# A change to a kernel

A Trainium2 kernel in Tile. Each change is traced through the code before it is run; then its result is given, and at the end why.

## The inputs

From the reference program:

~~~python
D_MODEL = 1024
BATCH = 1
SEQ = 1024
DEPTH = 1
CHUNK = 64
N_MIXERS = 2
EXPAND = 2
D_INNER = EXPAND * D_MODEL
SC_WIDTH = 3
SSD_HEAD_DIM = 64
SSD_HEADS = D_INNER // SSD_HEAD_DIM
SSD_GROUPS = 8
SSD_HPG = SSD_HEADS // SSD_GROUPS
SSD_STATE = 128
SSD_CONV = 4
SSD_XBC = D_INNER + 2 * SSD_GROUPS * SSD_STATE
SSD_IN = D_INNER + SSD_XBC + SSD_HEADS
N_SC_LAYERS = (DEPTH + N_MIXERS - 1) // N_MIXERS
N_SSD_LAYERS = DEPTH // N_MIXERS
EPS = 1e-6
kernel_name = "hybrid_shortconv_ssd_sandwich"
_drawn_inputs = setup_inputs
def setup_inputs(seed: int = 0) -> dict:
    key = jax.random.key(seed)
    ks = jax.random.split(key, 16)
    f32 = jnp.float32
    x = jax.random.normal(ks[0], (BATCH, SEQ, D_MODEL), f32)
    pre_norm = 1.0 + 0.02 * jax.random.normal(ks[1], (DEPTH, D_MODEL), f32)
    post_norm = 1.0 + 0.02 * jax.random.normal(ks[2], (DEPTH, D_MODEL), f32)
    sc_w_in = jax.random.normal(ks[3], (N_SC_LAYERS, D_MODEL, 4 * D_INNER), f32) * D_MODEL ** -0.5
    sc_conv_w = jax.random.normal(ks[4], (N_SC_LAYERS, SC_WIDTH, D_INNER), f32) * SC_WIDTH ** -0.5
    sc_w_out = jax.random.normal(ks[5], (N_SC_LAYERS, D_INNER, D_MODEL), f32) * D_INNER ** -0.5
    ssd_w_in = jax.random.normal(ks[6], (N_SSD_LAYERS, D_MODEL, SSD_IN), f32) * D_MODEL ** -0.5
    ssd_conv_w = jax.random.normal(ks[7], (N_SSD_LAYERS, SSD_CONV, SSD_XBC), f32) * SSD_CONV ** -0.5
    ssd_conv_b = 0.01 * jax.random.normal(ks[8], (N_SSD_LAYERS, SSD_XBC), f32)
    dt0 = jnp.exp(jax.random.uniform(ks[9], (N_SSD_LAYERS, SSD_HEADS), f32,
                                     math.log(1e-3), math.log(1e-1)))
    ssd_dt_bias = dt0 + jnp.log(-jnp.expm1(-dt0))
    ssd_a_log = jnp.log(jax.random.uniform(ks[10], (N_SSD_LAYERS, SSD_HEADS), f32, 1.0, 16.0))
    ssd_d_skip = 1.0 + 0.1 * jax.random.normal(ks[11], (N_SSD_LAYERS, SSD_HEADS), f32)
    ssd_norm = 1.0 + 0.02 * jax.random.normal(ks[12], (N_SSD_LAYERS, D_INNER), f32)
    ssd_w_out = jax.random.normal(ks[13], (N_SSD_LAYERS, D_INNER, D_MODEL), f32) * D_INNER ** -0.5
    return {"x": x, "pre_norm": pre_norm, "post_norm": post_norm,
            "sc_w_in": sc_w_in, "sc_conv_w": sc_conv_w, "sc_w_out": sc_w_out,
            "ssd_w_in": ssd_w_in, "ssd_conv_w": ssd_conv_w, "ssd_conv_b": ssd_conv_b,
            "ssd_dt_bias": ssd_dt_bias, "ssd_a_log": ssd_a_log, "ssd_d_skip": ssd_d_skip,
            "ssd_norm": ssd_norm, "ssd_w_out": ssd_w_out}
def setup_inputs(seed=0):
    import zlib
    import numpy as np
    out = dict(_drawn_inputs(seed))
    spreads = {}
    factors = {}
    for name, (base, spread) in spreads.items():
        noise = np.random.default_rng([zlib.crc32(name.encode()), seed]).standard_normal(out[name].shape)
        drawn = base * np.exp(spread * noise) if base else spread * noise
        out[name] = __import__('jax').numpy.asarray(drawn.astype(out[name].dtype))
    for name, factor in factors.items():
        out[name] = (out[name] * factor).astype(out[name].dtype)
    return out
~~~

## The kernel

This version passes the check below. Parts that the changes do not touch are left out, as marked.

~~~python
import heapq
from contextlib import ExitStack
import numpy as np
import concourse.bass as bass
import concourse.tile as tile
from concourse import mybir
from concourse.masks import make_identity
from concourse._compat import with_exitstack
F32 = mybir.dt.float32
F32R = mybir.dt.float32r
BF16 = mybir.dt.bfloat16
AF = mybir.ActivationFunctionType
ALU = mybir.AluOpType
EPS = 1e-6
WARM = 14
PAGES = 32
# ... lines 17 to 22 stand in the diff
    5, 6, 31, 29, 30, 28, 23, 0, 10, 11, 27, 26, 7, 4, 29, 31, 15, 16, 13, 3, 21, 22, 1, 20, 26, 27, 25, 30, 4, 7,
)
PLAN = {
# ... lines 26 to 42 left out
    "boost": {
# ... lines 44 to 77 left out
        5448: 1.19, 5450: -0.03, 5505: -0.12, 5571: 1.09, 5572: -1.26, 5601: 0.19, 5611: 0.27, 5679: -0.21,
        5749: -0.7, 5760: -1.44, 5769: 0.06, 5848: 0.14, 5925: -0.34, 5937: -1.08, 5990: -0.34, 6034: -0.07,
        6035: 2.55, 6087: 1.04, 6179: -0.46, 6188: -0.35, 6189: 1.07, 6228: -0.69, 6330: 0.39, 6433: -0.09,
# ... lines 81 to 87 stand in the diff
        self.tile, self.steps, self.ids, self.dtype = tile, steps, ids, dtype
    @property
    def shape(self):
        return (self.tile.parts, *self.ids.shape[1:])
    def _with(self, step, ids, dtype=None):
        return View(self.tile, self.steps + (step,), ids, dtype or self.dtype)
    def __getitem__(self, at):
        at = at if isinstance(at, tuple) else (at,)
        return self._with(("__getitem__", (at,), {}), self.ids[(slice(None), *at[1:])])
    def bitcast(self, dtype):
        ids = self.ids
        if dtype == BF16:
            ids = np.repeat(ids, 2, axis=-1)
        return self._with(("bitcast", (dtype,), {}), ids, dtype)
# ... lines 102 to 105 left out
    def rearrange(self, pattern, **sizes):
# ... lines 107 to 128 left out
        ids = self.ids.reshape([size[s] for s in flat_left])
        ids = ids.transpose([flat_left.index(s) for g in groups(right) for s in g])
        ids = ids.reshape([int(np.prod([size[s] for s in g])) for g in groups(right)])
        return self._with(("rearrange", (pattern,), sizes), ids)
    def real(self):
        out = self.tile.get()
        for name, args, kw in self.steps:
            if name == "__getitem__":
                at = args[0]
# ... lines 138 to 141 left out
class Tile(View):
    __slots__ = ("pool", "args", "kw", "made", "parts", "writes", "reads", "left", "space", "key", "read", "summed", "n", "slot")
    def __init__(self, pool, shape, dtype, kw):
        ids = np.arange(int(np.prod(shape[1:]))).reshape(1, *shape[1:])
        super().__init__(self, (), ids, dtype)
        self.pool, self.args, self.kw, self.made, self.parts = pool, (shape, dtype), kw, None, shape[0]
        self.writes, self.reads, self.left, self.read, self.summed = [], [], 0, False, False
        self.space, self.key = pool.space, (pool, kw["tag"])
        pool.plan.made += 1
        self.n = pool.plan.made
        self.slot = None
    def get(self):
        if self.made is None:
            kw = self.kw
            if kw["tag"] == "pg":
                kw = dict(kw, tag=f"pg{self.slot}", bufs=1)
            self.made = self.pool.pool.tile(list(self.args[0]), self.args[1], **kw)
        return self.made
class Pool:
    def __init__(self, plan, pool, bufs, space):
        self.plan, self.pool, self.bufs, self.space, self.gate, self.users = plan, pool, bufs, space, None, []
    def tile(self, shape, dtype, **kw):
        t = Tile(self, list(shape), dtype, kw)
        self.plan.room.setdefault(t.key, kw.get("bufs", self.bufs))
        if not self.plan.recording:
            if kw["tag"] == "pg":
                t.slot = self.plan.slots.pop(0)
            t.get()
            self.plan.taken.setdefault(t.key, []).append(t)
        return t
class Op:
    __slots__ = ("lock", "order", "base", "move", "others", "lead", "est", "engine", "name", "args", "kw", "n", "needs", "feeds", "dur", "lat", "waits", "late", "tiles", "news", "start", "ideal", "pos", "soft")
U_LAYOUT = (
    ((0, 3, 4), 320),
# ... lines 176 to 188 stand in the diff
            if n == 0:
# ... lines 190 to 196 stand in the diff
        self.low, self.pool = low, pool
    def tile(self, shape, dtype, tag, **kw):
        pool = self.low if int(tag[2:]) in LOW_PAGES else self.pool
        return pool.tile(shape, dtype, tag=tag, **kw)
class Engine:
    def __init__(self, plan, engine, name):
        self.plan, self.engine, self.name = plan, engine, name
    def __getattr__(self, name):
        return lambda *args, **kw: self.plan.call(self.engine, self.name, name, args, kw)
class Plan:
    ISSUE = {"sync": 0.3, "gpsimd": 1.2, "scalar": 0.1}
    def __init__(self, nc):
        self.nc, self.recording, self.ops, self.room, self.taken, self.made = nc, False, [], {}, {}, 0
        self.slots = list(HEAD_SLOTS)
        for name in ("tensor", "vector", "scalar", "gpsimd", "sync"):
            setattr(self, name, Engine(self, getattr(nc, name), name))
    def pool(self, pool, bufs, space="sbuf"):
        return Pool(self, pool, bufs, space)
    def swap(self, close, gone, make, bufs):
        new = Pool(self, None, bufs, "sbuf")
        op = Op()
        op.engine, op.name, op.n, op.needs, op.feeds, op.news, op.tiles = "none", None, len(self.ops), set(gone.users), [], [], set()
# ... lines 219 to 225 left out
        op.args, op.kw = turn, None
        self.ops.append(op)
        new.gate = op.n
        return new
# ... lines 230 to 235 stand in the diff
            return
        op = Op()
        op.engine, op.name, op.args, op.kw, op.n = where, (engine, name), args, kw, len(self.ops)
        outs = [a for a in args[:1] if isinstance(a, View)] + [kw[k] for k in ("accum_out",) if k in kw]
        ins = [a for a in args[1:] if isinstance(a, View)]
        ins += [a for k, a in kw.items() if isinstance(a, View) and k != "accum_out"]
# ... lines 242 to 253 stand in the diff
            t.summed |= where == "tensor"
            for past in (t.writes, t.reads):
                op.needs.update(o for a, b, o in past if a <= hi and b >= lo)
                past[:] = [x for x in past if not (lo <= x[0] and x[1] <= hi)]
# ... lines 258 to 264 left out
        psum = any(v.tile.space == "psum" for v in outs + ins)
# ... lines 266 to 290 left out
        self.recording, self.clock = True, 0.0
# ... lines 292 to 295 left out
        ops = self.ops
# ... lines 297 to 314 left out
        ops = self.ops
# ... lines 316 to 334 left out
                if op.tiles and not op.news and all(t.space == "dram" for t in op.tiles):
# ... lines 336 to 362 left out
    def arrange(self, p):
        ops = self.ops
# ... lines 365 to 370 left out
        slots = self.slots = [n for n in range(PAGES) if n not in held]
        todo = {e: [] for e in ("none", "tensor", "vector", "scalar", "gpsimd", "sync")}
        for op in ops:
            op.waits = len(op.needs)
# ... lines 375 to 407 left out
        def pick(e):
# ... lines 409 to 413 left out
            for k in range(len(q) - 1, -1, -1):
# ... lines 415 to 427 left out
                if first is None:
                    first = op
                    held = own[0] == "gpsimd" or "gpsimd" in wait
# ... lines 431 to 435 left out
        def take():
# ... lines 437 to 439 left out
            if op.late - p["take"] > t - self.shift or own[0] == "gpsimd" or "gpsimd" in wait:
# ... lines 441 to 446 left out
        own, wait = [None, None], {}
# ... lines 448 to 455 left out
        def pass_on(e):
            own[1] = None
            if own[0] is None and other[e] in wait:
                grant(other[e], wait.pop(other[e]), True)
        def turn(what):
# ... lines 461 to 477 left out
            elif other[e] in wait:
                grant(other[e], wait.pop(other[e]), True)
# ... lines 480 to 487 left out
        while left:
# ... lines 489 to 529 left out
            if not events:
                stuck = [(e, q[-1].name and q[-1].name[1], q[-1].waits, [x.kw["name"] for x in q[-1].news], q[-1].late) for e, q in todo.items() if q]
                live = sorted({x.kw["name"] for op in order for x in op.tiles if x.left and x.key[1] == "pg"})
                nxt = min((op.late - op.lead + self.shift for e, q in todo.items() if e not in ("tensor", "none") for op in q if op.waits == 0 and room(op)), default=None)
# ... lines 534 to 546 left out
            while events and events[0][0] <= t + 1e-9:
# ... lines 548 to 553 left out
                for o in op.feeds:
                    ops[o].waits -= 1
# ... lines 556 to 579 left out
        self.recording = False
# ... lines 581 to 585 left out
        self.ops = []
# ... lines 587 to 597 left out
):
    nc = plan = Plan(tc.nc)
    P = 128
    _, L, D = x.shape
    CI = w_out.shape[1]
    NT = L // P
    NK = D // P
    NC = CI // P
    HB = 512
    NE = D // HB
    TAPS = conv_w.shape[1]
    KH = NK // 2
    TH = NT // 2
# ... lines 611 to 617 left out
    small = plan.pool(ctx.enter_context(tc.tile_pool(name="small", bufs=2)), 2)
# ... lines 619 to 621 left out
    psum = plan.pool(ctx.enter_context(tc.tile_pool(name="psum", bufs=8, space=bass.MemoryType.PSUM)), 8, "psum")
    dram = plan.pool(ctx.enter_context(tc.tile_pool(name="dram", bufs=1, space=bass.MemoryType.DRAM)), 1, "dram")
    ctx.enter_context(tc.manual_schedule())
    def bank(name):
        return psum.tile([P, HB], F32, tag="bank", name=name)
    def page(name, dtype=F32, shape=(HB,)):
        return pages.tile([P, *shape], dtype, tag="pg", name=name, bufs=PAGES)
    def flat(t):
        return t.rearrange("p a b -> p (a b)")
# ... lines 631 to 636 left out
    TK = {"d": 0, "e": 1, "g": 2, "c": 3}
    y_d = dram.tile([P, NC, L], F32, tag="y_d", name="y_d")
    s_d = dram.tile([P, 4, CH, HB], F32, tag="s_d", name="s_d")
    t_d = dram.tile([P, 4, CH, HB], F32, tag="t_d", name="t_d")
    CQ = CH // 2
    tb_d = dram.tile([P, 2, 2, CQ, HB], F32, tag="tb_d", name="tb_d")
# ... lines 643 to 648 stand in the diff
        if also is None:
            nc.vector.tensor_scalar(ve, ss, more, None, op0=ALU.add)
        elif more is not EPS:
            nc.vector.tensor_scalar(ve, ss, more, also, op0=ALU.add, op1=ALU.add)
# ... lines 653 to 667 left out
    raws, sums, wt = {}, {}, {}
# ... lines 669 to 679 left out
    def block(p, n, k):
        return flat(raws[p, n, k])
    def add_s(p, kinds):
        if p >= len(PAIRS):
            return
        for i in kinds:
            if i == "d":
                t = block(p, 1, 0)
                nc.gpsimd.tensor_sub(t, block(p, 0, 0), t)
            else:
                t = page(f"s{i}_{p}")
                if i == "e":
                    nc.gpsimd.tensor_add(t, block(p, 1, 0), block(p, 1, 1))
                elif i == "c":
                    nc.gpsimd.tensor_sub(t, sums[p, "e"], block(p, 0, 0))
                else:
                    nc.gpsimd.tensor_sub(t, block(p, 0, 1), sums[p, "c"])
            sums[p, i] = t
    def split(src, hi, lo):
        nc.scalar.copy(hi, src)
        nc.vector.tensor_sub(lo, src, hi.bitcast(F32))
    def source(p, i):
        return block(p, *BLOCK[i]) if i in BLOCK else sums[p, i]
# ... lines 703 to 716 stand in the diff
        nc.scalar.copy(b, src)
# ... lines 718 to 727 stand in the diff
            split_high(p, i)
            split_low(p, i)
    ORDER = "abcedfg"
    UH, UL = {}, {}
    def new_u(i):
        u = up.tile([P, 2, KH, HB], F32R, tag="u", name=f"u_{i}")
        UH[i], UL[i] = u[:, 0], u[:, 1]
    for i in ORDER[:-1]:
# ... lines 736 to 748 stand in the diff
        first = i in "abe"
        if first and (p, which) not in banks:
            banks[p, which] = bank(f"p{which}_{p}")
        ps = banks[p, which]
        for k in range(KH) if ks is None else ks:
            hi, lo = (h[:, k * P : (k + 1) * P] for h in w)
            last = k == KH - 1
            one = first_walk(p, i, k)
            nc.tensor.matmul(walk(ps, one), lo, walk(UH[i][:, k], one), start=first and k == 0, stop=False, skip_group_check=True)
            nc.tensor.matmul(walk(ps), hi, walk(UL[i][:, k]), start=False, stop=False, skip_group_check=True)
            nc.tensor.matmul(walk(ps), hi, walk(UH[i][:, k]), start=False, stop=last, skip_group_check=True)
    sn, cvs = {}, {}
    def snap(p, i):
        t = page(f"sn{i}_{p}")
        nc.scalar.copy(t, banks[p, "v" if i == "e" else "x"])
        sn[p, i] = t
# ... lines 765 to 767 left out
    def after(p, i):
        c = p // 2
        x_, v_ = banks[p, "x"], banks.get((p, "v"))
        if i in "ace":
            snap(p, i)
        if i == "b":
            t = sn[p, "a"]
            nc.vector.tensor_add(t, banks[p, "y"], t)
        elif i == "d":
            t = sn[p, "e"]
            nc.vector.tensor_add(t, x_, t)
            if p % 2 and DEEP <= c < DEEP_F:
                for j in range(1, TAPS):
                    conv_tap(c, j)
            elif p == len(PAIRS) - 1 or p % 2 and by_seven("f", c) and not by_seven("g", c):
                conv_tap(c, TAPS - 1)
            if p % 2 and not late_conv(c):
                nc.gpsimd.tensor_mul(t, t, cvs[c][:, HB:])
        elif i == "f":
            t = sn[p, "c"]
            nc.vector.tensor_add(t, v_, t)
            if p % 2 and DEEP <= c < DEEP_F:
                return
            if p % 2:
                nc.scalar.activation(t, t, AF.Silu)
                nc.gpsimd.tensor_mul(cvs[c][:, HB:], t, sn[p, "e"])
            else:
                nc.gpsimd.tensor_mul(gpad[:, TAPS - 1 + HB :], t, sn[p, "e"])
        elif i == "g":
            if p % 2:
                last_muls(c)
            elif c < DEEP:
                start_conv(c)
    def last_muls(c):
        cv, x_ = cvs[c][:, :HB], banks[2 * c + 1, "x"]
        nc.vector.tensor_mul(cv, x_, cv)
# ... lines 804 to 809 stand in the diff
        nc.vector.tensor_mul(gpad[:, TAPS - 1 : TAPS - 1 + HB], banks[2 * c, "x"], sn[2 * c, "a"])
    def start_conv(c, beside=lambda: None):
# ... lines 812 to 817 left out
    def fetch_s(c):
        if c >= CH:
            ts = [page(f"s{e}_{c}") for e in (0, 1)]
            for e in (0, 1):
                nc.sync.dma_start(ts[e], y_d[:, c - CH, e * HB : (e + 1) * HB])
            far_y[c] = ts
# ... lines 824 to 862 left out
    def sums_plan(at):
        for (n, h), p in at.items():
            js = slice(h * CQ, (h + 1) * CQ)
            far = slice(CH + h * CQ, CH + (h + 1) * CQ)
            to = {i: t_d[:, TK[i], js] for i in "degc"}
            part = lambda rows, e: wov[:, rows, e * HB : (e + 1) * HB]
            src, more = {"e": (part(js, 0), part(js, 1)), "d": (part(js, 1), part(far, 1)),
                         "c": (to["e"], part(far, 1)), "g": (to["c"], part(far, 0))}[n]
            for b in range(CQ):
                SUM_AT.setdefault(max(p - 1, 2), []).append((to[n][:, b : b + 1], src[:, b : b + 1], False))
            for k in (0, 1):
                ks = slice(k * CQ // 2, (k + 1) * CQ // 2)
                SUM_AT.setdefault(p + k, []).append((to[n][:, ks], more[:, ks], True))
    def out_sums(p):
        for to, src, more in SUM_AT.get(p, ()):
# ... lines 878 to 889 left out
    hp = plan.pool(head.enter_context(tc.tile_pool(name="head", bufs=1, reuse_waits="tile")), 1)
    xa = hp.tile([P, TH, D], F32, tag="xa", name="xa")
    bt = flat(xa).rearrange("p (q k l) -> p q k l", q=2, k=KH)
    xb = up.tile([P, TH, D], F32, tag="u", name="xb")
# ... lines 894 to 905 left out
    behind = small.tile([P, 1], F32, tag="behind", name="behind", bufs=1)
# ... lines 907 to 910 left out
        for _ in range(n):
# ... lines 912 to 916 left out
        out, src = flat(UL["e"][:, :2])[:, c0:], xs[t][:, c0:]
        to = sq[:, t : t + 1] if to is None else to
# ... lines 919 to 924 left out
        src = xs[t][:, k * P : (k + 1) * P]
# ... lines 926 to 928 left out
    def by_tile(a):
        return a.rearrange("p (t l) -> p t l", t=TH)
# ... lines 931 to 943 left out
    def plain(p, n, half, part, kks=range(4), first=None, last=None):
# ... lines 945 to 947 left out
        ps, w = banks[p, n, half], plain_w[p, n, part]
        first = part == 0 if first is None else first
        last = part == 1 if last is None else last
        for j, kk in enumerate(kks):
# ... lines 952 to 959 left out
        sn[p, n] = t
# ... lines 961 to 965 left out
    deep = {}
# ... lines 967 to 989 left out
        part = xs[t] if t < TH - 1 else xs[t][:, : KH * P]
# ... lines 991 to 1005 left out
        i, kk = "ab"[k // KH], k % KH
# ... lines 1007 to 1061 left out
    def second(kk):
        t1, t2 = col(kk), col(kk + KH)
# ... lines 1064 to 1066 left out
        deep["f", kk] = page(f"deepf{kk}")
        nc.scalar.activation(deep["f", kk], p22, AF.Copy, scale=g2)
        nc.vector.scalar_tensor_tensor(t1, by_tile(p12), g1, by_tile(bt[:, 0, kk]), op0=ALU.mult, op1=ALU.subtract)
# ... lines 1070 to 1075 stand in the diff
            plain(0, n, 1, part, [kk], first=part == 1 and kk == 0, last=part == 0 and kk == KH - 1)
    product(1, "b", (0, 1))
    turn2(0)
# ... lines 1079 to 1096 left out
    for kk in (2, 3):
        for part in (1, 0):
# ... lines 1099 to 1104 left out
    def t_split(i, src):
        for j in range(2):
            hi, lo = (halves(u[i], j) for u in (UH, UL))
# ... lines 1108 to 1138 left out
    tmp = plan.pool(mixed.enter_context(tc.tile_pool(name="tmp", bufs=1, reuse_waits="tile")), 1)
    gpad = tmp.tile([P, TAPS - 1 + L], F32, tag="gpad", name="gpad")
    fetch(3)
    def first_tap(c):
        cvs[c] = tmp.tile([P, L], F32, tag="cv", name=f"cv_{c}")
        nc.scalar.activation(cvs[c], gpad[:, :L], AF.Copy, scale=tap(c, 0))
    def conv(c, beside=lambda: None):
# ... lines 1146 to 1174 left out
    HH, KQ = HB // 2, KH // 2
    deep_w = {}
    def deep_subs(z, ks):
        for k in ks:
            if z == "f":
                nc.sync.dma_start(uf_d[:, k], deep[z, k][:, HH:])
            (b11, b12), (b21, b22) = ((t[:, :HH], t[:, HH:]) for t in (deep[z, k], deep[z, k + KQ]))
            nc.gpsimd.tensor_sub(b12, b12, b11)
            nc.gpsimd.tensor_sub(b22, b22, b12)
            nc.gpsimd.tensor_sub(b11, b22, b11)
            nc.gpsimd.tensor_sub(b21, b21, b22)
    DEEP_U = {"c'": (KQ, HH), "d'": (0, 0), "g'": (KQ, 0), "e'": (0, HH)}
    def deep_split(z, i, by_bank=False):
# ... lines 1188 to 1194 stand in the diff
            b = beside().rearrange("p (k l) -> p k l", k=KQ)
            for k in range(KQ):
# ... lines 1197 to 1209 stand in the diff
        deep[z, c, part] = t
        if part == 0:
            nc.gpsimd.tensor_add(t[:, :HH], a21, a22)
            nc.gpsimd.tensor_sub(t[:, HH:], t[:, :HH], a11)
        else:
            nc.gpsimd.tensor_sub(t[:, :HH], a11, a21)
            nc.gpsimd.tensor_sub(t[:, HH:], a12, deep[z, c, 0][:, HH:])
    DEEP_W = {"a'": (0, 0), "b'": (0, HH), "e'": (1, 0), "c'": (1, HH), "d'": (2, 0), "f'": (2, HH), "g'": (3, 0)}
    def deep_prep(z, c, i):
# ... lines 1219 to 1221 left out
        if n == 3:
            w = page(f"dw{z}{n}_{c}", F32R, (2, HH))
            hi, lo = w[:, 0], w[:, 1]
            src = rows_of(z, c)[1][1]
        else:
            hi, lo = (page(f"dw{z}{n}{h}_{c}", F32R) for h in "hl")
# ... lines 1228 to 1230 left out
    DEEP_C = {"a'": ("x'", 0, 0), "b'": ("y'", 0, 0), "c'": ("x'", 0, 1), "f'": ("v'", 0, 1),
              "e'": ("v'", 1, 1), "d'": ("x'", 1, 1), "g'": ("x'", 1, 0)}
    def deep_product(z, c, i):
# ... lines 1234 to 1239 stand in the diff
            which, first = z + DEEP_C[i][0], i in ("a'", "b'", "e'")
            if first:
                banks[c, which] = bank(f"p{which[1]}2{z}_{c}")
            ps = banks[c, which]
# ... lines 1244 to 1250 stand in the diff
                uh, ul = (u[z][:, kk, l0 : l0 + HH] for u in (UH, UL))
            nc.tensor.matmul(walk(ps), lo, walk(uh), start=first and k == 0, stop=False, skip_group_check=True)
            nc.tensor.matmul(walk(ps), hi, walk(ul), start=False, stop=False, skip_group_check=True)
            nc.tensor.matmul(walk(ps), hi, walk(uh), start=False, stop=k == KQ - 1, skip_group_check=True)
    def deep_after(c, i):
# ... lines 1256 to 1258 left out
        if i == "d'":
# ... lines 1260 to 1263 left out
            elif by_seven("f", c):
# ... lines 1265 to 1267 left out
                first_tap(c)
            elif c < DEEP_F:
                gate(c)
# ... lines 1271 to 1276 stand in the diff
        g = gpad[:, TAPS - 1 + HB :]
        if i in ("b'", "g'"):
            t, v_ = (t0, banks[p, "v"]) if i == "b'" else (t1, banks[p + 1, "v"])
# ... lines 1280 to 1283 left out
        ps = banks[c, "f" + DEEP_C[i][0]][:, :HH]
# ... lines 1285 to 1295 left out
    def deep_after_g(c, i):
# ... lines 1297 to 1300 left out
        ps = banks[c, "g" + DEEP_C[i][0]][:, :HH]
# ... lines 1302 to 1314 left out
        else:
            x_ = banks[2 * c, "x"]
            nc.vector.tensor_add(t[:, HH:], ps, t[:, HH:])
# ... lines 1318 to 1323 stand in the diff
    UNITS = [(side, i, h) for i, h in OUT if i not in "bf" for side in "uy"]
    fetched, OP = [], {}
# ... lines 1326 to 1350 left out
        src = fetched[2]
# ... lines 1352 to 1405 left out
    def split_small(i, n):
# ... lines 1407 to 1410 left out
        for z, src in enumerate((small_src[i, "S4"], small_src[i, "X"])):
            for j in range(CQ // 2):
# ... lines 1413 to 1419 stand in the diff
        f7, g7 = (by_seven(z, c) for z in "fg")
        if p % 2 == 0:
            sub = {"e": "ba bb", "a": "bc be", "d": "fa fb"}
            if not f7:
                sub |= {"d": "", "f": "gb ga", "a": "bc be gf"}
        elif f7:
            sub = {"c": "fc fe", "e": "bf ff bd fd", "d": "bg fg gb ga", "a": "gf gc ge"}
        else:
# ... lines 1428 to 1433 stand in the diff
                slots += subs("gg gd", c - 1)
            slots += subs(sub.get(i, ""))
# ... lines 1436 to 1442 left out
    def load_ug():
        for k in range(KH):
            deep["g", k] = page(f"deepg{k}")
# ... lines 1446 to 1454 stand in the diff
        ("e", 2 * DEEP): lambda: (deep_split("b", "d'", True), deep_subs("f", [0, 1])),
        ("d", 2 * DEEP): load_ug,
        ("a", 2 * DEEP + 1): lambda: [deep_split("f", i, True) for i in ("c'", "e'", "d'")],
        ("c", 2 * DEEP + 1): lambda: (deep_split("b", "g'", True), deep_split("f", "g'", True)),
        ("e", 2 * DEEP + 1): lambda: deep_subs("g", [0, 1]),
        ("d", 2 * DEEP + 1): lambda: [deep_split("g", i, True) for i in ("c'", "e'", "g'", "d'")],
    }
# ... lines 1462 to 1468 stand in the diff
        while ready[0] < len(slots) and at[ready[0]] < at[n + 1] + LEAD:
            slot = slots[ready[0]]
# ... lines 1471 to 1477 stand in the diff
        if i in "acg":
            split_unit()
# ... lines 1480 to 1498 left out
    for n, slot in enumerate(slots):
        if slot[2:]:
# ... lines 1501 to 1507 left out
            if (z, i) != ("f", "c'"):
                prepare(n)
# ... lines 1510 to 1515 stand in the diff
                if (i, c) == ("d'", NC - 1):
                    at_end("g")
                continue
            deep_after(c, i)
            if (i, c) == ("f'", NC - 1):
                third_unit(0)
            elif i == "g'" and c == NC - 1:
# ... lines 1523 to 1532 stand in the diff
            first_chunk(i)
        if i == "c":
            if p % 2 and p // 2 < DEEP:
                nc.scalar.activation(sn[p, "a"], sn[p, "a"], AF.Silu)
# ... lines 1537 to 1550 stand in the diff
            if p % 2 and by_seven("g", p // 2) and f7 or p == END - 1:
                for part in (0, 1):
                    deep_sums("g", p // 2, part)
# ... lines 1554 to 1559 left out
            if p in TODO:
                add_t(TODO[p])
            out_sums(p)
# ... lines 1563 to 1568 stand in the diff
                if f7 and (q, "c") not in wt:
                    split_w(q, "c")
                if not late_conv(prev):
# ... lines 1572 to 1576 left out
        elif i == "g":
            if p % 2 and q <= END and q // 2 >= DEEP:
                deep_sums("b", q // 2, 0)
        elif i == "a":
# ... lines 1581 to 1591 stand in the diff
            fetch_unit()
        if p == END:
            at_end(i)
    add_y(NC - 1)
    p2 = plan.swap(mixed.close, tmp, lambda: ctx.enter_context(tc.tile_pool(name="p2", bufs=1, reuse_waits="tile")), 1)
# ... lines 1597 to 1604 left out
    C11, C12 = ([acc[:, j, q] for q in range(TH)] for j in range(2))
    C22 = []
    xr = {}
    ob = {}
    def out_mm(i, h, q):
# ... lines 1610 to 1612 left out
        ps, u, y = ob[which, q], OP["u", i, h], OP["y", i, h]
        for k in range(CQ):
            hi, lo = (y[:, z, k, q * P : (q + 1) * P] for z in (0, 1))
            first, last = i in "abe" and h == 0 and k == 0, h == 1 and k == CQ - 1
# ... lines 1617 to 1651 left out
    def finish(t):
# ... lines 1653 to 1657 left out
        if t < TH:
            z = o[late]
# ... lines 1660 to 1667 stand in the diff
        store(t, early, o[early])
        if t < TH:
            store(t, late, z)
    def combine(i, q):
        x_, v_ = ob["x", q], ob.get(("v", q))
        if i == "a":
            nc.scalar.copy(C11[q], x_)
        elif i == "c":
            nc.scalar.copy(C12[q], x_)
        elif i == "d":
            nc.vector.tensor_add(C22[q], x_, C22[q])
# ... lines 1679 to 1685 stand in the diff
        if t + 2 < NT:
            load_res(t + 2)
        (finish_last if t == NT - 1 else finish)(t)
    def small_mm(of_, i):
        which = {"b'": "y'", "e'": "v'", "f'": "v'"}.get(i, "x'")
        first = i in ("a'", "b'", "e'")
# ... lines 1692 to 1698 left out
        if i in OUT_B:
            n, b0 = OUT_B[i]
            uh, ul = (small_op[of_, n][:, z, :, b0 : b0 + HH] for z in (0, 1))
        else:
            uh, ul = (small_op[of_, "X"][:, 1, z] for z in (0, 1))
        for j in (0, 1):
            ps = ob[which][:, j * HH : (j + 1) * HH]
            for k in range(CQ):
                hi, lo = (y[:, k, j * P : (j + 1) * P] for y in (yh, yl))
# ... lines 1708 to 1795 left out
def kernel(**inputs):
# ... lines 1797 to 1801 left out
    for name in _INS:
        a = np.ascontiguousarray(inputs[name])
        arrays[f"in_{name}"] = a
        args.append(
            nc.dram_tensor(f"in_{name}", a.shape, mybir.dt.from_np(a.dtype), kind="ExternalInput").ap()
        )
    shape = arrays["in_x"].shape
    args.append(nc.dram_tensor("out_0", shape, F32, kind="ExternalOutput").ap())
# ... lines 1810 to 1813 left out
~~~

## The check

Each version is built for the chip and then run in the instruction-level simulator with its race detector on. The run must end, and the outputs must be finite and agree with the reference within bounds. A version can fail by a data race, a semaphore race, a deadlock, NaN or inf, wrong values, a read of memory that it has not written, or a refusal by the build. The simulator fills memory that was never written with NaN and refuses most reads of bytes that still belong to an earlier tile. Tile gives a tile its slot at its first write; tiles of one tag take their slots in the order in which the code first writes them, while other ready work may be reordered; a deadlock over slots is found when the kernel is built.

## Change 1, to the kernel above

~~~diff
--- before.py
+++ after.py
@@ -17,6 +17,8 @@
 DEEP = 2
 DEEP_F = 2
 DEEP_G = 2
+DEEP_E = 4
+LAST_E = 14
 LEAD = 7.0
 HEAD_SLOTS = (
     0, 23, 31, 30, 29, 28, 27, 26, 25, 24, 22, 21, 20, 1, 19, 18, 2, 17, 16, 15, 14, 3, 13, 12, 11, 10, 4, 7, 9, 8,
@@ -81,7 +83,7 @@
         6485: -0.79, 6552: 1.57,
     },
 }
-BY_BANK_DEEP = (("b", 0), ("b", 1), ("b", 2), ("f", 0), ("f", 2))
+BY_BANK_DEEP = tuple((z, n) for z in "befg" for n in range(4))
 class View:
     __slots__ = ("tile", "steps", "ids", "dtype")
     def __init__(self, tile, steps, ids, dtype):
@@ -176,13 +178,19 @@
     ((1, 2, 5, 6), 192),
 )
 LOW_PAGES = (3, 10, 11, 13, 15, 16, 5, 6, 8, 9)
-U_SLOTS = (5, 4, 2, 6, 1, 3, 0, 0, 5, 2, 6, 4, 1, 3, 0, 5, 2, 6, 4, 1, 6, 3, 0, 4, 2, 5, 6, 1, 0, 3, 2, 4, 5, 6, 0, 4, 1, 5, 3, 6, 0, 2)
+U_SLOTS = {
+    "u_a": 5, "u_b": 4, "u_c": 2, "u_e": 6, "u_d": 1, "u_f": 3, "xb": 0, "u_g": 0, "ou_a0": 5, "oy_a0": 2,
+    "ou_a1": 6, "oy_a1": 4, "oB1_b": 1, "oB3_b": 3, "oA1_b": 0, "oA2_b": 5, "oB2_b": 2, "oA3_b": 6, "ox_b": 4,
+    "oy_c0": 1, "ou_c0": 6, "oy_c1": 3, "ou_c1": 0, "oy_e0": 4, "ou_e0": 2, "oy_e1": 5, "ou_e1": 6, "oA1_f": 1,
+    "oB1_f": 0, "oB2_f": 3, "oA2_f": 2, "oA3_f": 4, "oB3_f": 5, "ox_f": 6, "ou_d0": 0, "oy_d0": 4, "oy_d1": 1,
+    "ou_d1": 5, "oy_g0": 3, "ou_g0": 6, "oy_g1": 0, "ou_g1": 2,
+}
 def gap(ctx, tc, name, size):
     if size:
         ctx.enter_context(tc.tile_pool(name=name, bufs=1)).tile([128, size // 4], F32, tag=name, name=name)
 class Shelves:
     def __init__(self, ctx, tc):
-        self.at, self.slots = {}, list(U_SLOTS)
+        self.at = {}
         for n, (slots, room) in enumerate(U_LAYOUT):
             pool = ctx.enter_context(tc.tile_pool(name=f"up{n}", bufs=1))
             self.at.update({s: pool for s in slots})
@@ -190,7 +198,7 @@
                 self.low = ctx.enter_context(tc.tile_pool(name="low_pages", bufs=1))
             gap(ctx, tc, f"room{n}", room)
     def tile(self, shape, dtype, tag, **kw):
-        s = self.slots.pop(0)
+        s = U_SLOTS[kw["name"]]
         return self.at[s].tile(shape, dtype, tag=f"u{s}", **dict(kw, bufs=1))
 class Pages:
     def __init__(self, low, pool):
@@ -230,6 +238,12 @@
     @staticmethod
     def plain(a):
         return a.real() if isinstance(a, View) else a
+    def behind(self, n):
+        if self.recording:
+            self.ops[-1].needs.add(n)
+    @staticmethod
+    def reach(v):
+        return (0, 1 << 30) if v.tile.space == "psum" else (int(v.ids.min()), int(v.ids.max()))
     def call(self, engine, where, name, args, kw):
         if not self.recording:
             getattr(engine, name)(*(self.plain(a) for a in args), **{k: self.plain(a) for k, a in kw.items()})
@@ -242,12 +256,12 @@
         op.needs, op.feeds, op.news, op.lock, op.move = set(), [], [], False, 0.0
         op.tiles = {v.tile for v in outs + ins}
         for v in ins:
-            lo, hi = int(v.ids.min()), int(v.ids.max())
+            lo, hi = self.reach(v)
             op.needs.update(o for a, b, o in v.tile.writes if a <= hi and b >= lo)
             v.tile.reads.append((lo, hi, op.n))
             v.tile.read = True
         for v in outs:
-            lo, hi = int(v.ids.min()), int(v.ids.max())
+            lo, hi = self.reach(v)
             t = v.tile
             if t.made is None and not t.writes:
                 op.news.append(t)
@@ -643,6 +657,8 @@
     tx_d = dram.tile([P, 2, CQ, HB // 2], F32, tag="tx_d", name="tx_d")
     ug_d = dram.tile([P, KH, HB], F32, tag="ug_d", name="ug_d")
     uf_d = dram.tile([P, CQ // 2, HB // 2], F32, tag="uf_d", name="uf_d")
+    ue_d = dram.tile([P, KH, HB], F32, tag="ue_d", name="ue_d")
+    us_d = dram.tile([P, 3, 2, HB], F32, tag="us_d", name="us_d")
     def rstd(ss, name, more=EPS, also=None):
         n = ss.shape[-1]
         ve, rs = (small.tile([P, n], F32, tag=f"{tag}{n}", name=f"{tag}_{name}") for tag in ("ve", "rs"))
@@ -703,14 +719,13 @@
     def split_high(p, i):
         wt[p, i] = [page(f"w{i}{h}_{p}", F32R) for h in "hl"]
         nc.scalar.copy(wt[p, i][0], source(p, i))
-    LAST = {"b": NC, "f": NC - 1, "g": NC - 2}
+    LAST = {"b": NC, "f": NC - 1, "g": NC - 1, "e": LAST_E}
     def by_seven(z, c):
-        return {"b": DEEP, "f": DEEP_F, "g": DEEP_G}[z] <= c < LAST[z]
+        return {"b": DEEP, "f": DEEP_F, "g": DEEP_G, "e": DEEP_E}[z] <= c < LAST[z]
     beside_bank = []
     def beside():
-        if not beside_bank:
-            beside_bank.append(bank("beside"))
-        return beside_bank[0]
+        beside_bank.append(bank(f"beside{len(beside_bank)}"))
+        return beside_bank[-1]
     def split_by_bank(src, hi, lo):
         b = beside()[:, : src.shape[-1]]
         nc.scalar.copy(hi, src)
@@ -718,10 +733,14 @@
         nc.vector.tensor_sub(lo, b, hi.bitcast(F32))
     def split_low(p, i):
         hi, lo = wt[p, i]
-        nc.vector.tensor_sub(lo, source(p, i), hi.bitcast(F32))
+        src = source(p, i)
+        if by_seven("f", p // 2):
+            src = beside()
+            nc.scalar.copy(src, source(p, i))
+        nc.vector.tensor_sub(lo, src, hi.bitcast(F32))
     def split_w(p, kinds):
         for i in kinds if p < len(PAIRS) else "":
-            if i in "adg" and by_seven("f", p // 2):
+            if by_seven("f", p // 2):
                 wt[p, i] = [page(f"w{i}{h}_{p}", F32R) for h in "hl"]
                 split_by_bank(source(p, i), *wt[p, i])
                 continue
@@ -736,13 +755,16 @@
         new_u(i)
     banks = {}
     FIRST = {(0, "d"): (32, 8), (1, "a"): (32, 8)}
+    FIRST_E = {(0, "d"): (8, 16), (1, "c"): (64, 4), (1, "d"): (4, 64)}
     def walk(a, first=None):
         h, n = first or (a.shape[-1] // 16, 4)
         return a.rearrange("p (h c n) -> p c h n", h=h, n=n)
     def first_walk(p, i, k):
         if k or p // 2 < 2:
             return None
-        return FIRST.get((p % 2, i))
+        if p % 2 == 0 and i == "a" and DEEP_E < p // 2 <= LAST_E:
+            return (8, 16)
+        return (FIRST_E if DEEP_E <= p // 2 < LAST_E else FIRST).get((p % 2, i))
     def product(p, i, ks=None):
         w = wt[p, i]
         which = {"b": "y", "e": "v", "f": "v"}.get(i, "x")
@@ -804,6 +826,12 @@
         nc.vector.tensor_mul(cv, cv, sn[2 * c + 1, "a"])
         if not late_conv(c):
             y_done(c, cvs.pop(c))
+    def gate_row(c):
+        p = 2 * c + 1
+        for t in (sn[p, "c"], sn[p, "a"]):
+            nc.scalar.activation(t, t, AF.Silu)
+        to = sn[p, "e"] if late_conv(c) else cvs[c][:, HB:]
+        nc.gpsimd.tensor_mul(to, sn[p, "c"], sn[p, "e"])
     def late_conv(c):
         return by_seven("g", c) and c < NC - 1
     def gate(c):
@@ -1070,6 +1098,7 @@
         nc.vector.scalar_tensor_tensor(t2, by_tile(p22), g2, t1, op0=ALU.mult, op1=ALU.subtract)
         nc.scalar.copy(by_tile(UH["e"][:, kk]), t1)
         low("f", kk, p22, kk + KH)
+        nc.sync.dma_start(by_tile(ue_d[:, kk]), t1)
         nc.vector.tensor_sub(by_tile(UL["e"][:, kk]), t1, by_tile(UH["e"][:, kk]).bitcast(F32))
     def plain_late(kk, part):
         for n in (0, 1):
@@ -1188,7 +1217,9 @@
         k0, l0 = DEEP_U[i]
         ls = slice(l0, l0 + HH)
         own = i != "e'"
-        if own:
+        if own and z == "e":
+            deep[z, i] = [page(f"us{i[0]}{h}", F32R, (KQ, HH)) for h in "hl"]
+        elif own:
             deep[z, i] = [tmp.tile([P, KQ, HH], F32R, tag="ub", name=f"u{z}{i[0]}{h}_deep", bufs=18) for h in "hl"]
         his, los = deep[z, i] if own else (UH[z][:, :KQ, ls], UL[z][:, :KQ, ls])
         if by_bank:
@@ -1197,13 +1228,26 @@
                 nc.scalar.copy(his[:, k], deep[z, k0 + k][:, ls])
                 nc.scalar.copy(b[:, k], deep[z, k0 + k][:, ls])
             nc.vector.tensor_sub(los, b, his.bitcast(F32))
+            if own and z == "e":
+                for n, t in enumerate(deep.pop((z, i))):
+                    nc.sync.dma_start(us_d[:, "cdg".index(i[0]), n], flat(t).bitcast(F32))
             return
         for k in range(KQ):
             split(deep[z, k0 + k][:, ls], his[:, k], los[:, k])
     def rows_of(z, c):
         return [(t[:, :HH], t[:, HH:]) for t in (row_of(z, p) for p in (2 * c, 2 * c + 1))]
+    def fetch_us(c):
+        for n, i in enumerate("cdg"):
+            deep["e", i + "'", c] = [page(f"us{i}{h}_{c}", F32R, (KQ, HH)) for h in "hl"]
+            for k, t in enumerate(deep["e", i + "'", c]):
+                nc.sync.dma_start(flat(t).bitcast(F32), us_d[:, n, k])
+    def ahead_e(c):
+        add_s(2 * c + 1, "ecdf")
+        for part in (0, 1):
+            deep_sums("e", c, part)
+        fetch_us(c)
     def row_of(z, p):
-        return sums[p, "f"] if z == "f" else block(p, z == "g", 1)
+        return sums[p, z] if z in "ef" else block(p, z == "g", 1)
     def deep_sums(z, c, part):
         (a11, a12), (a21, a22) = rows_of(z, c)
         t = page(f"ds{z}{part}_{c}")
@@ -1234,6 +1278,12 @@
         n, off = DEEP_W[i]
         if z == "f" and i in ("b'", "g'"):
             ps, first = banks[2 * c + (i == "g'"), "v"], False
+        elif z == "e" and i in ("b'", "f'", "g'"):
+            b = (2 * c + (i == "g'"), "v")
+            first = b not in banks
+            if first:
+                banks[b] = bank(f"pv_{b[0]}")
+            ps = banks[b][:, HH if i == "f'" else 0 :]
         elif z == "g" and i in ("b'", "f'", "g'"):
             ps, first = banks[2 * c + (i == "g'"), "x"][:, HH if i == "f'" else 0 :], False
         else:
@@ -1244,7 +1294,9 @@
         ps = ps[:, :HH]
         for k in range(KQ):
             hi, lo = (h[:, off + k * P : off + (k + 1) * P] for h in deep_w[z, c, n])
-            if (z, i) in deep:
+            if (z, i, c) in deep:
+                uh, ul = (t[:, k] for t in deep[z, i, c])
+            elif (z, i) in deep:
                 uh, ul = (t[:, k] for t in deep[z, i])
             else:
                 kk, l0 = {"a'": (k, 0), "b'": (k + KQ, 0), "e'": (k, HH), "f'": (k + KQ, HH)}[i]
@@ -1271,6 +1323,31 @@
                 first_tap(c)
             else:
                 start_conv(c)
+    def deep_after_e(c, i):
+        if i in ("b'", "f'"):
+            return
+        if i == "g'":
+            v_ = banks[2 * c + 1, "v"]
+            ps, t = banks[c, "ex'"][:, :HH], page(f"es1_{c}")
+            nc.scalar.copy(t[:, :HH], ps)
+            nc.vector.tensor_add(v_[:, :HH], v_[:, :HH], t[:, :HH])
+            nc.vector.tensor_add(v_[:, HH:], banks[c, "ev'"][:, :HH], t[:, :HH])
+            snap(2 * c + 1, "e")
+            after(2 * c, "d")
+            return
+        if i == "d'":
+            return
+        ps = banks[c, "e" + DEEP_C[i][0]][:, :HH]
+        if i == "a'":
+            deep["e", c, "s"] = page(f"es0_{c}")
+        t = deep["e", c, "s"]
+        if i != "e'":
+            nc.scalar.copy(t[:, HH:] if i == "c'" else t[:, :HH], ps)
+        else:
+            v_ = banks[2 * c, "v"]
+            nc.vector.tensor_add(t[:, HH:], ps, t[:, HH:])
+            nc.vector.tensor_add(v_, v_, t)
+            snap(2 * c, "e")
     def deep_after_f(c, i):
         p = 2 * c
         t0, t1 = sn[p, "c"], sn.get((p + 1, "c"))
@@ -1318,6 +1395,8 @@
             nc.vector.tensor_add(x_, x_, t)
             if late_conv(c):
                 gate(c)
+                if by_seven("e", c) and by_seven("e", c + 1):
+                    first_tap(c)
                 for part in (0, 1):
                     deep_sums("b", c + 1, part)
     OUT = [(i, h) for i in "abcefdg" for h in (0, 1)]
@@ -1413,7 +1492,7 @@
                 split(flat2(src[j]), t[:, z, 0, 2 * j : 2 * j + 2], t[:, z, 1, 2 * j : 2 * j + 2])
     END = len(PAIRS) - 1
     TODO = {2 * DEEP_F + 3 + 2 * j: j + CH for j in range(CH)}
-    sums_plan({(n, h): 15 + 4 * "ecdg".index(n) + 2 * h for n in "ecdg" for h in (0, 1)})
+    sums_plan({(n, h): 7 + 6 * "ecdg".index(n) + 3 * h for n in "ecdg" for h in (0, 1)})
     slots = [("a", 2), ("b", 2)]
     for p in range(2, len(PAIRS)):
         q, c = p + 1, p // 2
@@ -1428,6 +1507,35 @@
             sub = {"c": "gc ge", "e": "bf bd", "f": "bg gg gd"}
         def subs(todo, c=c):
             return [(z, s + "'", c) for z, s in todo.split() if by_seven(z, c)]
+        def more(todo, c=c):
+            slots.extend((z, s + "'", c) for z, s in todo.split() if by_seven(z, c))
+        e7, e7_last, e7_next = (by_seven("e", n) for n in (c, c - 1, c + 1))
+        if e7 and p % 2 == 0:
+            slots.append(("c", p))
+            if e7_last:
+                more("gf gc ge", c - 1)
+                more("ea eb")
+                slots.append(("d", p))
+                more("gg gd", c - 1)
+                more("ef ec")
+            else:
+                more("gg gd", c - 1)
+                more("ea eb")
+                slots.append(("d", p))
+                more("ef ec")
+            slots += [("e", p), ("a", q)]
+            more("ee ed eg ba bb")
+            continue
+        if e7:
+            slots += [("c", p), ("e", p)]
+            more("bc be fa fb")
+            slots.append(("d", p))
+            more("bf bd fc fe bg")
+            slots.append(("a", q))
+            more("ff fd fg ga gb")
+            if not e7_next:
+                more("gf gc ge")
+            continue
         for i in "ced" if f7 else "cedf":
             slots.append((i, p))
             if i == "c" and p % 2 == 0:
@@ -1446,9 +1554,16 @@
             nc.sync.dma_start(deep["g", k], ug_d[:, k])
     def restore_u(z):
         t = page(f"u{z}", shape=(KQ, HH))
-        nc.sync.dma_start(t, ug_d[:, :KQ, HH:] if z == "g" else uf_d)
+        nc.sync.dma_start(t, uf_d if z == "f" else (ug_d if z == "g" else ue_d)[:, :KQ, HH:])
         split(t, *(u[z][:, :KQ, HH:] for u in (UH, UL)))
+    def load_ue():
+        for k in range(KH):
+            deep["e", k] = page(f"deepe{k}")
+            nc.sync.dma_start(deep["e", k], ue_d[:, k])
     UNDER = {
+        ("d", 2 * DEEP_E - 2): load_ue,
+        ("c", 2 * DEEP_E - 1): lambda: deep_subs("e", [0, 1]),
+        ("e", 2 * DEEP_E - 1): lambda: [deep_split("e", i, True) for i in ("c'", "e'", "d'", "g'")],
         ("e", 2 * DEEP - 1): lambda: deep_subs("b", [0]),
         ("f", 2 * DEEP - 1): lambda: deep_subs("b", [1]),
         ("c", 2 * DEEP): lambda: (deep_split("b", "c'", True), deep_split("b", "e'", True)),
@@ -1462,7 +1577,7 @@
     at, t = [], 0.0
     for slot in slots:
         at.append(t)
-        t += 0.72 if slot[2:] else 2.72
+        t += 0.69 if slot[2:] else 0.0 if slot[0] == "e" and by_seven("e", slot[1] // 2) else 2.65
     at.append(t)
     ready = [2]
     def prepare(n):
@@ -1471,7 +1586,7 @@
             if slot[2:]:
                 z, i, c = slot
                 deep_prep(z, c, i)
-            elif slot[::-1] not in wt:
+            elif slot[::-1] not in wt and not (slot[0] == "e" and by_seven("e", slot[1] // 2)):
                 split_w(*slot[::-1])
             ready[0] += 1
     def at_end(i):
@@ -1510,6 +1625,11 @@
             if z == "f":
                 if not early:
                     deep_after_f(c, i)
+                if i == "g'" and by_seven("e", c):
+                    gate_row(c)
+                continue
+            if z == "e":
+                deep_after_e(c, i)
                 continue
             if z == "g":
                 deep_after_g(c, i)
@@ -1523,10 +1643,14 @@
                 nc.scalar.activation(sn[2 * c + 1, "a"], sn[2 * c + 1, "a"], AF.Silu)
             continue
         i, p = slot
-        f7 = by_seven("f", p // 2)
-        product(p, i)
+        f7, e7 = (by_seven(z, p // 2) for z in "fe")
+        hook = i == "e" and e7
+        if not hook:
+            product(p, i)
         ahead = DEEP <= (p - (i == "a")) // 2 < DEEP_F and (i, p % 2) in (("d", 1), ("a", 0))
         for step in (after, prepare) if ahead else (prepare, after):
+            if step is after and (hook or i == "d" and e7 and p % 2 == 0):
+                continue
             step(*((n,) if step is prepare else (p, i)))
         q, prev = p + 1, p // 2 - 1
         if p == 2:
@@ -1537,14 +1661,15 @@
             if q in TODO:
                 fetch_t(TODO[q])
             if p % 2 == 0 and p > 2:
-                if late_conv(prev):
+                if not late_conv(prev):
+                    fetch_s(prev)
+                elif not (e7 and by_seven("e", prev)):
                     first_tap(prev)
-                else:
-                    fetch_s(prev)
             if p % 2 == 0 and p // 2 >= DEEP and not late_conv(prev):
                 deep_sums("b", p // 2, 1)
         elif i == "e":
-            add_s(q, "ecdf" if f7 else "ec")
+            if not (e7 and p % 2 == 0):
+                add_s(q, "ecdf" if f7 else "ec")
             if f7 and p % 2 == 0:
                 for part in (0, 1):
                     deep_sums("f", p // 2, part)
@@ -1563,6 +1688,8 @@
         elif i == "d":
             if p + 2 <= END:
                 fetch(p + 2)
+            if p % 2 and by_seven("e", p // 2 + 1):
+                ahead_e(p // 2 + 1)
             if not f7:
                 add_s(q, "d")
             if p % 2 == 0 and p > 2:
@@ -1581,11 +1708,8 @@
             if p % 2 and prev > 0 and late_conv(prev):
                 y_done(prev, done[prev])
                 add_y(prev)
-            if p % 2 == 0 and prev >= DEEP:
-                for t in (sn[p - 1, "c"], sn[p - 1, "a"]):
-                    nc.scalar.activation(t, t, AF.Silu)
-                to = sn[p - 1, "e"] if late_conv(prev) else cvs[prev][:, HB:]
-                nc.gpsimd.tensor_mul(to, sn[p - 1, "c"], sn[p - 1, "e"])
+            if p % 2 == 0 and prev >= DEEP and not by_seven("e", prev):
+                gate_row(prev)
         if DEEP < NC and (i, p) in UNDER:
             UNDER[i, p]()
         if p == END - 1 and i in "cd":
@@ -1660,8 +1784,10 @@
             nc.vector.scalar_tensor_tensor(z, z, rs, gl, op0=ALU.mult, op1=ALU.mult)
             nc.gpsimd.tensor_add(z, z, r[late])
         else:
+            summed = len(plan.ops) - 2
             z = page(f"gx{t}")
             nc.vector.tensor_mul(z, o[late], gl)
+            plan.behind(summed)
             nc.vector.scalar_tensor_tensor(z, z, rs, r[late], op0=ALU.mult, op1=ALU.add)
             store(t, late, z)
         nc.vector.scalar_tensor_tensor(o[early], o[early], rs, r[early], op0=ALU.mult, op1=ALU.add)
@@ -1679,7 +1805,7 @@
         elif i == "e":
             C22.append(page(f"c22_{q}"))
             nc.scalar.copy(C22[q], v_)
-            nc.vector.tensor_add(C12[q], v_, C12[q])
+            nc.vector.tensor_add(C12[q], C22[q], C12[q])
         else:
             norm_square(q + TH, 0)
     def finish_row(t):
~~~

### Trace

1. The diff, in order:
 - `DEEP_E = 4`, `LAST_E = 14`; `BY_BANK_DEEP` covers all z, n.
 - `U_SLOTS` becomes keyed by name.
 - `behind` adds an ordering edge; `reach` widens PSUM accesses to the whole tile.
 - DRAM `ue_d` [P,4,512] and `us_d` [P,3,2,512].
 - `LAST["g"]` goes from 14 to 15; "e" is added.
 - `beside()` takes a new bank per call; `split_low` and `split_w` go through banks.
 - `FIRST_E` walks; `gate_row` factored out; `ue_d` store in `second`.
 - `deep_split`, `fetch_us`, `ahead_e`, `row_of`, `deep_product` and `deep_after_e` handle z="e".
 - `first_tap` moves for e rows; `sums_plan` positions, slot lists, `restore_u`, `load_ue`, `UNDER` and slot times change.
 - The hook skips `product(p,"e")`.
 - `finish` gets an edge; `combine` reads `C22[q]`.

2. U slots. The old list starts 5,4,2,6,1,3,0,0,5,2,6,4,1,3,0. The dict gives u_a 5, u_b 4, u_c 2, u_e 6, u_d 1, u_f 3, xb 0, u_g 0, ou_a0 5, oy_a0 2, ou_a1 6, oy_a1 4, oB1_b 1, oB3_b 3, oA1_b 0. It holds 42 names against 42 entries, in the same sequence. The names `u_{i}` and `xb` match their calls.

3. Which c use e? 4..13. Row 8 (c=4, previous not e) gives c, gg gd(3), ea eb, d, ef ec, e(hook), a(9), ee ed eg, ba bb. Row 10 gives c, gf gc ge(4), ea eb, d, gg gd(4), ef ec, e, a, and the same tail. Row 27 (c=13) ends with gf gc ge because c=14 is not e, and row 28 then takes `subs("gg gd", c - 1)`. No product is dropped or doubled.

4. Are the sums ready for c=4? At (e,7) `add_s(8,"ecdf")` runs. At (d,7) `fetch(9)` precedes `ahead_e(4)`, which makes sums of 9 and then `deep_sums("e",4,·)` from `sums[8,"e"]` and `sums[9,"e"]`. Kind "d" overwrites `block(p,1,0)` only after "e" has read it. For c=5 the e hook at p=9 adds p=10, before (d,9). For c=14 `ahead_e` is not called, and (e,28) adds 29 since e7 is false.

5. Could preparation run ahead of the sums? LEAD is 7.0. From the end of (d,9): five deep slots 3.45, a 2.65, five more 3.45, then c 2.65, so ea is 12.2 or more away. From (d,7): 2.76 + 2.65 + 2.07 is already 7.48. For ba, from the end of ge: 1.38 + 2.65 + 2.76 + 0 + 2.65 + 2.07 = 11.5. The b sums traced in `deep_after_g` at that point come first.

6. The e operands. `load_ue` runs at (d,6), `deep_subs("e")` at (c,7), the splits at (e,7), and `fetch_us(4)` at (d,7), later than (e,7) in "ced". `us_d[:, "cdg".index(..), n]` is written and read back with the same indices; each page is 2 x 256 = 512 elements. The split of e' overwrites `UH["e"][:, :KQ, HH:]` after `product(7,"e")` is traced. The accesses to `us_d` go through the same `writes`/`reads` lists, so the planner puts the reload after the store; Tile, which tracks the DRAM tile, adds the wait that the Trainium skill's DMA page demands, because two DMAs are not ordered by sharing an engine.

7. `product(28,"e")` needs the original second half of `UH["e"]`. `restore_u` now knows "e" and reads `ue_d[:, :KQ, HH:]`, matching `dma_start(by_tile(ue_d[:, kk]), t1)`, where `t1` is exactly what `UH["e"]` was copied from. The call of `restore_u` is in left-out lines; nothing printed shows it missing.

8. PSUM bits, even row. e b' with `first` True starts `pv_8` on columns 0..255, clearing the bank's bits. f' writes columns 256..511 with start False onto clear bits, so it overwrites. The Trainium skill's PSUM page states this rule: accumulate where the bit is set, overwrite where clear. At e', `tensor_add(v_, v_, t)` has one PSUM input, and the bits stay set. f b' later adds to columns 0..255 over that value, and `first` is False for it.

9. Odd row. e g' starts `pv_9` on columns 0..255. VectorE adds t to the left half and writes `ev'` + t to the right half, so all 512 columns hold data before `snap(9,"e")`. f g' accumulates only on columns 0..255, whose bits are set. Do the sums agree? C12 = (a+c)+e'+f', C21 = (a+c+d)+g', C22 = (a+c+d)+e'. x' takes a, c, d in the order ea, ec, ed before eg. Consistent with `DEEP_C`.

10. The skipped steps. `after(8,"d")` is skipped at d and runs in `deep_after_e` g', after `snap(8,"e")`. Is `banks[8,"x"]` intact? ga and gb(4), which add to it, come in row 9, later. `after(9,"d")` does run and finds `sn[9,"e"]` from eg. `gate_row(4)` at fg finds a (slot a(9)), c, and e plus d complete.

11. gpad. `gate(c)` follows ge. In e rows ge moves past slot c, so a `first_tap` at slot c would read the ungated half. It is moved behind `gate`, under `by_seven("e", c) and by_seven("e", c + 1)`, and slot c skips it under `e7 and by_seven("e", prev)`: same pairs. The other half's next writer, f b', is now in the odd row. The remaining taps of a late conv stand in left-out lines. If they sat in slot d, the multiply by the odd x bank would precede gg gd(prev) in rows 10..26. The visible `if not late_conv(prev):` at d points to the other path there, and `last_muls` carries its own `late_conv` test, but the line is unseen.

12. `LAST["g"]` = 15: c=14 becomes late. `first_tap(14)` at (c,30), after ge(14) in row 29; gg gd(14) after c(30); `y_done(14, done[14])` at (a,31). `deep_after_g` makes the b sums for 15, and slot c skips its own copy because `late_conv(14)` holds. `after(30,"f")` writes gpad only after c, e, d.

13. Walks: (8,16), (64,4), (4,64) divide 512 with c = 4, 2, 2, applied alike to bank and operand, so each column keeps its pair.

14. `sums_plan`: e at 7..11, d 13..17, c 19..23, g 25..29. c's copy from `to["e"]` is at 18, after 11; g's at 24 for h=0, after c's 20, and at 27 for h=1, after c's 23. All lie before 31.

15. `behind(summed)` names op len-2, older than the `tensor_mul`, so no cycle. `C22[q]` is copied from `v_` one line before it is read. `split_low` gives VectorE one PSUM and one SBUF input.

16. Space. Six `us` pages and two sum pages per c join 32 pages, and beside banks rotate in eight. The planner places them, and its left-out lines decide whether it gets stuck; no count can be formed.

17. Weighing. No printed line yields a fault. The riskiest new access is f g' accumulating on `pv_{2c+1}` after VectorE wrote it, closed by the bits that e g' set. What remains is page or bank deadlock in the planner, then wrong values from the unseen restore or late conv. A pass is forecast.

Verdict before the run: it passes the check (chance of passing: 77 in 100).

### Result

The version passed the check.

## Why change 1 passed

A near version was refused by the build:

~~~text
ValueError: only gpsimd can initiate dmas that cast (dtypes that differ, or float32r to float32r), but attempted to cast in_=AP(tensor=Tile(name='usch_1828', shape=VecI64([128, 2, 256]), dtype=dt.float32r, base_partition=0, manual_sbuf_range=None, manual_base_name=None, donated_from=None), offset=0, ap=[[512, 128], [1, 512]], const_val=None, runtime_checks=(), dep_tracking_offset=None) to out=AP(tensor=Tile(name='us_d_100', shape=VecI64([128, 3, 2, 512]), dtype=dt.float32r, base_partition=0, manual_sbuf_range=None, manual_base_name=None, donated_from=None), offset=0, ap=[[3072, 128], [1, 512]], const_val=None, runtime_checks=(), dep_tracking_offset=None)
[cut]
~~~

From that version to this one (the hunks that bear on the fault; 12 others are left out):

~~~diff
--- before.py
+++ after.py
@@ -653,5 +659,5 @@
     uf_d = dram.tile([P, CQ // 2, HB // 2], F32, tag="uf_d", name="uf_d")
     ue_d = dram.tile([P, KH, HB], F32, tag="ue_d", name="ue_d")
-    us_d = dram.tile([P, 3, 2, HB], F32R, tag="us_d", name="us_d")
+    us_d = dram.tile([P, 3, 2, HB], F32, tag="us_d", name="us_d")
     def rstd(ss, name, more=EPS, also=None):
         n = ss.shape[-1]
@@ -1216,5 +1231,5 @@
             if own and z == "e":
                 for n, t in enumerate(deep.pop((z, i))):
-                    nc.sync.dma_start(us_d[:, "cdg".index(i[0]), n], flat(t))
+                    nc.sync.dma_start(us_d[:, "cdg".index(i[0]), n], flat(t).bitcast(F32))
             return
         for k in range(KQ):
@@ -1226,5 +1241,5 @@
             deep["e", i + "'", c] = [page(f"us{i}{h}_{c}", F32R, (KQ, HH)) for h in "hl"]
             for k, t in enumerate(deep["e", i + "'", c]):
-                nc.sync.dma_start(flat(t), us_d[:, n, k])
+                nc.sync.dma_start(flat(t).bitcast(F32), us_d[:, n, k])
     def ahead_e(c):
         add_s(2 * c + 1, "ecdf")
~~~

The version holds because the e operands kept through DRAM move as plain float32. `deep_split` makes them as `F32R` pages. `flat(t).bitcast(F32)` views them as float32 on the way out, `us_d` is an `F32` tile, and `fetch_us` loads into another `bitcast(F32)` view of an `F32R` page. Both sides of each DMA are then float32, so it is no cast, `nc.sync` may issue it and the bits pass unchanged.

The near version had `us_d` as `F32R` and no bitcast on either call. The message names that store: `in_` is `usch_1828`, float32r, and `out` is `us_d_100`, float32r, refused because "only gpsimd can initiate dmas that cast (dtypes that differ, or float32r to float32r)". The rule comes from the message. The Trainium skill's DMA page agrees: a float32r source is read as float32, so a float32r destination always casts, and casting belongs to GpSimd. The old load in `fetch_us`, float32r on both sides, falls under the same rule; the build stopped at the store, so the load is not run. Changing `us_d` to `F32` alone would have left differing dtypes, so both bitcasts are needed too.

On a chip. No chip run of this version is shown, and a pass in the simulator leaves that open.

The trace in hindsight. The forecast was right, but no step decided the dtype risk: step 6 checked the indices, size and order of `us_d`, never the dtype of the two DMAs.

Step 10 is false in "ga and gb(4), which add to it": `g` `a'` takes its own bank in the `else` branch; of the two only `b'` goes to `banks[2 * c, "x"]`.

Step 14 is false in "d 13..17, c 19..23": "ecdg" gives c 13..17 and d 19..23. "c's copy from `to["e"]` is at 18" should be 12 (h=0) and 15 (h=1), after e ends at 8 and 11. "after c's 20" and "after c's 23" should be 14 and 17. Its conclusion survives.

Steps 7, 11 and 16 rested on left-out lines: the restore call, the late taps and the planner. The pass settles these for the simulator.

To carry over. When a change sends float32r tiles through a DMA on the sync queue, check the dtype of both access patterns: float32r to float32r counts as a cast, so view the SBUF side as float32 and declare the DRAM tile float32.
